# A change to a kernel

A Trainium2 kernel in Tile for eight cores. Each change is traced through the code before it is run; then its result is given, and at the end why.

## The reference

~~~python
import math
import jax, jax.numpy as jnp
from jax import lax
import numpy as np
D_MODEL = 1024
BATCH = 1
SEQ = 1024
DEPTH = 2
GRID_W = 64
N_HEADS = 16
N_KV_HEADS = 4
HEAD_DIM = D_MODEL // N_HEADS
GROUP = N_HEADS // N_KV_HEADS
Q_BLOCK = 128
ROPE_THETA = 10000.0
ATTN_QKV = N_HEADS * HEAD_DIM + 2 * N_KV_HEADS * HEAD_DIM
GLA_HEADS = 4
GLA_DK = D_MODEL // 2 // GLA_HEADS
GLA_DV = D_MODEL // GLA_HEADS
GLA_QK = GLA_HEADS * GLA_DK
GLA_V = GLA_HEADS * GLA_DV
GATE_RANK = 16
GATE_TAU = 16.0
GLA_CHUNK = 64
GLA_IN = 2 * GLA_QK + 2 * GLA_V + 2 * GATE_RANK
D_FF = 4 * D_MODEL
N_MIXERS = 2
N_ATTN = (DEPTH + 1) // 2
N_GLA = DEPTH // 2
EPS = 1e-6
kernel_name = 'hybrid_gqa_axialrope_bigla_sqrelu'
def rmsnorm(x, g):
    x32 = x.astype(jnp.float32)
    y = x32 * lax.rsqrt(jnp.mean(x32 * x32, axis=-1, keepdims=True) + EPS)
    return (y * g.astype(jnp.float32)).astype(x.dtype)
def rope_angles(pos, dim):
    inv = ROPE_THETA ** (-jnp.arange(0, dim, 2, dtype=jnp.float32) / dim)
    ang = pos.astype(jnp.float32)[:, None] * inv[None, :]
    return jnp.cos(ang), jnp.sin(ang)
def apply_rot(x, cos, sin):
    half = x.shape[-1] // 2
    x32 = x.astype(jnp.float32)
    x1, x2 = x32[..., :half], x32[..., half:]
    c = cos[None, :, None, :]
    s = sin[None, :, None, :]
    return jnp.concatenate([x1 * c - x2 * s, x2 * c + x1 * s], axis=-1).astype(x.dtype)
def axial_rope(x, rope):
    cr, sr, cc, sc = rope
    half = HEAD_DIM // 2
    return jnp.concatenate([apply_rot(x[..., :half], cr, sr), apply_rot(x[..., half:], cc, sc)], axis=-1)
def attention_mixer(h, w_qkv, q_g, k_g, w_o, rope):
    B, S, _ = h.shape
    qkv = h @ w_qkv
    q, k, v = jnp.split(qkv, [N_HEADS * HEAD_DIM, (N_HEADS + N_KV_HEADS) * HEAD_DIM], axis=-1)
    q = rmsnorm(q.reshape(B, S, N_HEADS, HEAD_DIM), q_g)
    k = rmsnorm(k.reshape(B, S, N_KV_HEADS, HEAD_DIM), k_g)
    v = v.reshape(B, S, N_KV_HEADS, HEAD_DIM)
    q = axial_rope(q, rope)
    k = axial_rope(k, rope)
    n_blk = S // Q_BLOCK
    qb = jnp.moveaxis(q.reshape(B, n_blk, Q_BLOCK, N_KV_HEADS, GROUP, HEAD_DIM), 1, 0)
    scale = 1.0 / math.sqrt(HEAD_DIM)
    def block(qblk):
        s = jnp.einsum('bqhgd,bkhd->bhgqk', qblk, k, preferred_element_type=jnp.float32) * scale
        p = jax.nn.softmax(s, axis=-1).astype(v.dtype)
        return jnp.einsum('bhgqk,bkhd->bqhgd', p, v)
    o = lax.map(block, qb)
    o = jnp.moveaxis(o, 0, 1).reshape(B, S, N_HEADS * HEAD_DIM)
    return o @ w_o
def gla_chunked(q, k, v, logg):
    B, S, H, DK = q.shape
    DV = v.shape[-1]
    N = S // GLA_CHUNK
    to_c = lambda t: t.reshape(B, N, GLA_CHUNK, H, t.shape[-1]).transpose(0, 3, 1, 2, 4)
    q, k, v, logg = to_c(q), to_c(k), to_c(v), to_c(logg)
    b = jnp.cumsum(logg, axis=3)
    qe = q * jnp.exp(b)
    ke = k * jnp.exp(-b)
    mask = jnp.tril(jnp.ones((GLA_CHUNK, GLA_CHUNK), dtype=bool))
    a = jnp.einsum('bhncd,bhnjd->bhncj', qe, ke)
    a = jnp.where(mask, a, 0.0)
    o_intra = jnp.einsum('bhncj,bhnjv->bhncv', a, v)
    b_last = b[..., -1:, :]
    kd = k * jnp.exp(b_last - b)
    chunk_kv = jnp.einsum('bhncd,bhncv->bhndv', kd, v)
    decay = jnp.exp(b_last[..., 0, :])
    def step(state, inp):
        dec, ckv = inp
        return dec[..., None] * state + ckv, state
    init = jnp.zeros((B, H, DK, DV), jnp.float32)
    _, s_before = lax.scan(step, init, (jnp.moveaxis(decay, 2, 0), jnp.moveaxis(chunk_kv, 2, 0)))
    s_before = jnp.moveaxis(s_before, 0, 2)
    o = o_intra + jnp.einsum('bhncd,bhndv->bhncv', qe, s_before)
    return o.transpose(0, 2, 3, 1, 4).reshape(B, S, H, DV)
def gla_mixer(h, w_in, w_gate_up, b_gate, out_g, w_o):
    B, S, _ = h.shape
    f32 = jnp.float32
    proj = h @ w_in
    q, k, v, r, z = jnp.split(proj, [GLA_QK, 2 * GLA_QK, 2 * GLA_QK + GLA_V, 2 * GLA_QK + 2 * GLA_V], axis=-1)
    q = q.astype(f32).reshape(B, S, GLA_HEADS, GLA_DK) * (GLA_DK ** -0.5)
    k = k.astype(f32).reshape(B, S, GLA_HEADS, GLA_DK)
    v = v.astype(f32).reshape(B, S, GLA_HEADS, GLA_DV)
    z = z.astype(f32).reshape(B, S, 2, GATE_RANK)
    logit = jnp.einsum('bsir,ire->bsie', z, w_gate_up.astype(f32)) + b_gate.astype(f32)
    logg = (jax.nn.log_sigmoid(logit) / GATE_TAU).reshape(B, S, 2, GLA_HEADS, GLA_DK)
    o_f = gla_chunked(q, k, v, logg[:, :, 0])
    flip = lambda t: jnp.flip(t, axis=1)
    o_b = flip(gla_chunked(flip(q), flip(k), flip(v), flip(logg[:, :, 1])))
    o = rmsnorm(o_f + o_b, out_g).reshape(B, S, GLA_V)
    o = o * jax.nn.silu(r.astype(f32))
    return o.astype(h.dtype) @ w_o
def sq_relu_mlp(h, w_in, w_out):
    return jnp.square(jax.nn.relu(h @ w_in)) @ w_out
def setup_float32(seed: int = 0) -> dict:
    key = jax.random.key(0)
    ks = jax.random.split(key, 16)
    nrm = lambda k, shape, fan_in: jax.random.normal(k, shape, jnp.float32) * (fan_in ** -0.5)
    gain = lambda k, shape: 1.0 + 0.05 * jax.random.normal(k, shape, jnp.float32)
    return {
        'x': jax.random.normal(ks[0], (BATCH, SEQ, D_MODEL), jnp.float32),
        'norm_mix': gain(ks[1], (DEPTH, D_MODEL)),
        'norm_mlp': gain(ks[2], (DEPTH, D_MODEL)),
        'attn_w_qkv': nrm(ks[3], (N_ATTN, D_MODEL, ATTN_QKV), D_MODEL),
        'attn_q_norm': gain(ks[4], (N_ATTN, HEAD_DIM)),
        'attn_k_norm': gain(ks[5], (N_ATTN, HEAD_DIM)),
        'attn_w_o': nrm(ks[6], (N_ATTN, N_HEADS * HEAD_DIM, D_MODEL), N_HEADS * HEAD_DIM),
        'gla_w_in': nrm(ks[7], (N_GLA, D_MODEL, GLA_IN), D_MODEL),
        'gla_w_gate_up': nrm(ks[8], (N_GLA, 2, GATE_RANK, GLA_QK), GATE_RANK),
        'gla_b_gate': 0.1 * jax.random.normal(ks[9], (N_GLA, 2, GLA_QK), jnp.float32),
        'gla_out_norm': gain(ks[10], (N_GLA, GLA_DV)),
        'gla_w_o': nrm(ks[11], (N_GLA, GLA_V, D_MODEL), GLA_V),
        'mlp_w_in': nrm(ks[12], (DEPTH, D_MODEL, D_FF), D_MODEL),
        'mlp_w_out': nrm(ks[13], (DEPTH, D_FF, D_MODEL), D_FF),
        'final_norm': gain(ks[14], (D_MODEL,)),
    }
def reference_float32(x, norm_mix, norm_mlp, attn_w_qkv, attn_q_norm, attn_k_norm, attn_w_o,
              gla_w_in, gla_w_gate_up, gla_b_gate, gla_out_norm, gla_w_o,
              mlp_w_in, mlp_w_out, final_norm):
    S = x.shape[1]
    rows = S // GRID_W
    row = jnp.repeat(jnp.arange(rows, dtype=jnp.int32), GRID_W)
    col = jnp.tile(jnp.arange(GRID_W, dtype=jnp.int32), rows)
    cr, sr = rope_angles(row, HEAD_DIM // 2)
    cc, sc = rope_angles(col, HEAD_DIM // 2)
    rope = (cr, sr, cc, sc)
    h = x
    for i in range(DEPTH):
        j = i // N_MIXERS
        hn = rmsnorm(h, norm_mix[i])
        if i % N_MIXERS == 0:
            h = h + attention_mixer(hn, attn_w_qkv[j], attn_q_norm[j], attn_k_norm[j], attn_w_o[j], rope)
        else:
            h = h + gla_mixer(hn, gla_w_in[j], gla_w_gate_up[j], gla_b_gate[j], gla_out_norm[j], gla_w_o[j])
        h = h + sq_relu_mlp(rmsnorm(h, norm_mlp[i]), mlp_w_in[i], mlp_w_out[i])
    return rmsnorm(h, final_norm)
_drawn_inputs = setup_float32
def setup_float32(seed=0):
    import zlib
    import numpy as np
    out = dict(_drawn_inputs(seed))
    spreads = {}
    factors = {'attn_q_norm': 8.0, 'attn_k_norm': 8.0, 'gla_b_gate': 3.001, 'gla_out_norm': 2.938}
    for name, (base, spread) in spreads.items():
        noise = np.random.default_rng([zlib.crc32(name.encode()), seed]).standard_normal(out[name].shape)
        drawn = base * np.exp(spread * noise) if base else spread * noise
        out[name] = __import__('jax').numpy.asarray(drawn.astype(out[name].dtype))
    for name, factor in factors.items():
        out[name] = (out[name] * factor).astype(out[name].dtype)
    return out
def setup_inputs():
    return {k: jnp.asarray(v).astype(jnp.bfloat16) for k, v in setup_float32(0).items()}
def reference(**inputs):
    out = reference_float32(**{k: v.astype(jnp.float32) for k, v in inputs.items()})
    return jax.tree.map(lambda v: v.astype(jnp.bfloat16), out)
~~~

## The kernel

This version passes the check below. Parts that the changes do not touch are left out, as marked.

~~~python
import numpy as np
import ml_dtypes
from concourse import mybir, bass
from concourse.libnrt import PhysicalAddress, get_dma_mask_from_physical, logical_to_physical_core_id
AF = mybir.ActivationFunctionType
OP = mybir.AluOpType
AX = mybir.AxisListType
F32 = mybir.dt.float32
BF = mybir.dt.bfloat16
F16 = mybir.dt.float16
GROUPS = [list(range(8))]
EPS = 1e-6
NBF = ml_dtypes.bfloat16
def input_shard_spec():
    return {"x": (None, ("core_a", "core_b", "hbm"), None)}
def _peers(arm):
    me = arm.logical % 8
    base = arm.logical - me
    out = []
    for r in range(8):
        ph = logical_to_physical_core_id(base + r, arm.node_id_4, trn_type="TRN2")
        out.append((r, PhysicalAddress.from_phys(ph), get_dma_mask_from_physical(arm.pa.phys, ph)))
    return me, out
def _tables():
    t = {}
    eye = np.eye(128, dtype=np.float32)
    perm = np.zeros((128, 128), np.float32)
    sgn = np.zeros(128, np.float32)
    for d in range(128):
        e = d + 16 if (d % 32) < 16 else d - 16
        perm[e, d] = 1.0
        sgn[d] = -1.0 if (d % 32) < 16 else 1.0
    blk = np.zeros((128, 128), np.float32)
    blk[:64, :64] = 1 / 64
    blk[64:, 64:] = 1 / 64
    inv = (np.float32(10000.0) ** (-np.arange(0, 32, 2, dtype=np.float32) / np.float32(32))).astype(np.float32)
    rope = np.zeros((8, 128, 256), np.float32)
    d = np.arange(128)
    isrow = (d % 64) < 32
    for c in range(8):
        pos = c * 128 + np.arange(128)
        p = np.where(isrow[:, None], (pos // 64)[None, :], (pos % 64)[None, :]).astype(np.float32)
        ang = (p * inv[d % 16][:, None]).astype(np.float32)
        rope[c, :, :128] = np.cos(ang)
        rope[c, :, 128:] = np.sin(ang) * sgn[:, None]
    t["rope"] = rope.reshape(1024, 256)
    e64 = np.zeros((128, 128), np.float32)
    e64[:, 64] = 1
    e0 = np.zeros((128, 128), np.float32)
    e0[:, 0] = 1
    t["c16"] = np.concatenate([eye, perm, e64, e0, eye * (-1 / 64)], axis=1).astype(np.float16)
    j = np.arange(128)[:, None]
    c = np.arange(128)[None, :]
    same = (j // 64) == (c // 64)
    s = 1 / 16
    bf_ = s * (same & (j <= c))
    kdf = s * ((j < 64) & (c < 64) & (j > c))[:, :64]
    qsf = s * (j <= c)[:, 64:]
    bb_ = s * (same & (j >= c))
    kdb = s * ((j >= 64) & (j < c))[:, 64:]
    qsb = s * (j >= c)[:, :64]
    tf = np.concatenate([bf_, kdf, qsf], axis=1)
    tb = np.concatenate([bb_, kdb, qsb], axis=1)
    tsf = s * (j > c)
    tsb = s * (j < c)
    t["cbf"] = np.concatenate(
        [eye, blk, np.full((128, 128), 1 / 1024, np.float32), tf, tb, tsf, tsb], axis=1
    ).astype(NBF)
    t["mask"] = np.concatenate([(j <= c), (j >= c)], axis=1).astype(NBF)
    m = np.zeros((8, 7, 8, 2), np.float32)
    for me in range(8):
        for sl in range(7):
            src = (me + 1 + sl) % 8
            for jj in range(8):
                if src < jj < me:
                    m[me, sl, jj, 0] = 1
                if me < jj < src:
                    m[me, sl, jj, 1] = 1
    t["segm"] = np.repeat(m.reshape(8, 1, 112), 128, axis=1).reshape(1024, 112).astype(np.float32)
    return t
def kernel(tc, ins, outs):
    nc = tc.nc
    V, S, T, G = nc.vector, nc.scalar, nc.tensor, nc.gpsimd
    out = outs[0]
    tabs = {k: nc.inline_tensor(v, name="tab_" + k) for k, v in _tables().items()}
    pid_sp = nc.sync.partition_id()
    pid_v = nc.vector.partition_id()
    wp = tc.alloc_tile_pool(name="wp", bufs=10)
    cp = tc.alloc_tile_pool(name="cp", bufs=1)
    pp = tc.alloc_tile_pool(name="pp", bufs=1, space=bass.MemoryType.PSUM)
    ppa = tc.alloc_tile_pool(name="ppa", bufs=1, space=bass.MemoryType.PSUM)
    def psA(dt=F32, shape=(128, 1024)):
        return ppa.tile(list(shape), dt, tag="A", name="psA", bufs=2)
    def psB(dt=F32, shape=(128, 512)):
        return pp.tile(list(shape), dt, tag="B", name="psB", bufs=4)
    def ct(shape, dt, name, bufs=1):
        return cp.tile(list(shape), dt, name=name, tag=name, bufs=bufs)
    wdma = []
    gate = [None]
    DEPTH = 2
    def after(i, j):
        tc.add_manual_dep(i, j.name, mybir.DependencyInfo(mybir.DependencyClass.Sync, mybir.DependencyReason.DATA),
                          reason="order")
    def behind(i, j):
        tc.add_manual_dep(i, j.name, mybir.DependencyInfo(mybir.DependencyClass.NoSync, mybir.DependencyReason.DATA),
                          reason="order")
    def load_w(src):
        t = wp.tile([128, 4096], BF, tag="w", name="w")
        a, n = src.shape[1], src.shape[2]
        v = t[:, : a * n].rearrange("p (a n) -> p a n", a=a)
        i = nc.sync.dma_start(out=v, in_=src).ins
        if len(wdma) >= DEPTH:
            after(i, wdma[-DEPTH])
        if gate[0] is not None:
            after(i, gate[0])
            gate[0] = None
        wdma.append(i)
        return v
    def bc(ap, n):
        return ap.unsqueeze(1).to_broadcast([128, n, ap.shape[-1]])
    ap_ = tc.alloc_tile_pool(name="ap", bufs=1)
    def at(shape, dt, name, bufs=1):
        return ap_.tile(list(shape), dt, name=name, tag=name, bufs=bufs)
    xin = ct([128, 1024], BF, "xin")
    nc.sync.dma_start(out=xin[:], in_=ins["x"][0])
    cbf = ct([128, 1152], BF, "cbf")
    c16 = at([128, 640], F16, "c16")
    gst = ct([16, 128], BF, "gst")
    gst2 = ct([16, 128], BF, "gst2")
    nc.scalar.dma_start(out=cbf[:, 0:128], in_=tabs["cbf"][:, 0:128])
    nc.sync.dma_start(out=gst[:, :], in_=ins["norm_mix"].rearrange("l (k p) -> (l k) p", p=128))
    S.preload_act_table_set("natural_log_exp_and_others")
    nc.scalar.dma_start(out=c16[:], in_=tabs["c16"][:, :])
    qkn = ct([2, 128], BF, "qkn")
    for i, nm in enumerate(("attn_q_norm", "attn_k_norm")):
        nc.gpsimd.dma_start(out=qkn[i:i + 1, :].rearrange("p (a d) -> p a d", a=2),
                            in_=ins[nm][:, :].unsqueeze(1).to_broadcast([1, 2, 64]))
    wqkv = ins["attn_w_qkv"][0].rearrange("(k p) n -> p k n", p=128)
    w_kv = load_w(wqkv[:, :, 1024:1536])
    nc.scalar.dma_start(out=cbf[:, 128:1152], in_=tabs["cbf"][:, 128:1152])
    nc.scalar.dma_start(out=gst2[:, :], in_=ins["norm_mlp"].rearrange("l (k p) -> (l k) p", p=128))
    rope = at([128, 256], F32, "rope")
    nc.sync.dma_start(out=rope[:], in_=tabs["rope"][bass.ds(pid_sp * 128, 128), :])
    w_q = [load_w(wqkv[:, :, t * 512:(t + 1) * 512]) for t in range(2)]
    ident = cbf[:, 0:128]
# ... lines 146 to 152 left out
    identn = c16[:, 512:640]
    epsT = ct([128, 1], F32, "epsT")
    V.memset(epsT[:], EPS)
    def rsqrt(dst, src, tmp, scale=1.0):
        S.activation(tmp, src, AF.Ln, bias=epsT[0:src.shape[0]], scale=scale)
        S.activation(dst, tmp, AF.Exp, scale=-0.5)
    def norm_bc(sq, ps, name):
        for k in range(8):
            T.matmul(ps[:, 0:128], lhsT=onesm, rhs=sq[:, k, :], start=(k == 0), stop=(k == 7))
        tmp = ct([128, 128], F32, "rtmp")
        r = ct([128, 128], F32, name)
        rsqrt(r[:], ps[:, 0:128], tmp[:])
        return r
    ss = ct([128, 4], F32, "ss")
    sqx = ct([128, 8, 128], BF, "sq")
    S.activation(sqx[:].rearrange("p k t -> p (k t)"), xin[:], AF.Square, accum_out=ss[:, 0:1])
    rsqrt(ss[:, 2:3], ss[:, 0:1], ss[:, 1:2], scale=1.0 / 1024)
    xr = at([128, 1024], F16, "xr")
    V.tensor_scalar(xr[:], xin[:], ss[:, 2:3], None, OP.mult)
    gT = ct([128, 32], F32, "gT")
    gmix = [gT[:, 0:8], gT[:, 8:16]]
    gmlp = [gT[:, 16:24], gT[:, 24:32]]
    def gain_cols(dst, src, n):
        gps = psB()
        T.matmul(gps[:, 0:n], lhsT=src, rhs=ident[0:n, 0:n], start=True, stop=True)
        V.tensor_copy(dst, gps[:, 0:n])
    gain_cols(gT[:, 0:16], gst[:, :], 16)
    xnT = at([128, 8, 128], F16, "xnT")
    for hf in range(2):
        xps = psB(F16, (128, 4, 128))
        for k in range(4):
            T.transpose(xps[:, k, :], xr[:, (hf * 4 + k) * 128:(hf * 4 + k + 1) * 128], ident16)
        V.tensor_mul(xnT[:, hf * 4:hf * 4 + 4, :], xps[:], gmix[0][:, hf * 4:hf * 4 + 4].unsqueeze(2).to_broadcast([128, 4, 128]))
    def scaled(hg, src, g):
        for k in range(8):
            G.tensor_scalar(hg[:, k, :], src[:, k, :], g[:, k:k + 1], 0.0, OP.mult, OP.add)
    def outp(acc, w2, src, k0, k1):
        if k1 < 8:
            order = [(d, k) for k in range(k0, k1) for d in range(8)]
        else:
            order = [(d, k) for d in range(8) for k in range(k0, k1)]
        for d, k in order:
            T.matmul(acc[d // 4][:, d % 4, :], lhsT=w2[d // 4][:, k, (d % 4) * 128:(d % 4 + 1) * 128], rhs=src[:, k, :],
                     start=(k == 0 and d % 4 == 0), stop=(k == 7 and d % 4 == 3))
    def residual(acc, hprev, hg, g, hname):
        xg = ct([128, 8, 128], BF, "xg")
        for k in range(8):
            V.scalar_tensor_tensor(xg[:, k, :], acc[k // 4][:, k % 4, :], g[:, k:k + 1], hg[:, k, :], OP.mult, OP.add)
        h = ct([128, 8, 128], F32, hname)
        sq = ct([128, 8, 128], BF, "sq")
        for i in range(2):
            V.tensor_add(h[:, i * 4:i * 4 + 4, :], acc[i][:], hprev[:, i * 4:i * 4 + 4, :])
            S.activation(sq[:, i * 4:i * 4 + 4, :], h[:, i * 4:i * 4 + 4, :], AF.Square)
        return xg, h, sq
# ... lines 207 to 264 left out
    gate[0] = last_mine[0]
    kvall = at([128, 8, 516], F16, "kvall")
    with tc.collective(replica_groups=GROUPS, shared_outs=[kvall[:]], sems=1) as cc:
        inc = cc.remote_dma_broadcast_einops(kvall[:], mine[:], remote_sem=cc.sems[0], repeat="R p f -> S p R f")
        cc.wait_inc(cc.sems[0], inc, acquire=[kvall[:]])
    w_qp = [at([128, 8, 512], BF, "wqp%d" % t) for t in range(2)]
    for t in range(2):
# ... lines 272 to 282 left out
    def kall(g, r0, r1):
        j = g // 2
        return kvall[:, r0:r1, j * 128:(j + 1) * 128]
# ... lines 286 to 290 left out
    def s1(g, i):
        ro = 64 if g % 2 == 0 else 0
        ps = psA()
        for hf in range(2):
            T.matmul(ps[:, hf * 512:(hf + 1) * 512], lhsT=qa[g][:, i, :], rhs=kall(g, hf * 4, hf * 4 + 4),
                     start=True, stop=True)
        V.reduce_max(mz[g % 2][:, i, ro:ro + 1], ps[:], axis=AX.X)
    def mrow(g):
        ro = 64 if g % 2 == 0 else 0
        mr = psB()
        for ii in range(4):
            T.matmul(mr[:, ii * 128:(ii + 1) * 128], lhsT=mz[g % 2][:, ii, :], rhs=identn,
                     start=True, stop=True)
        S.copy(qa[g][ro:ro + 1].rearrange("p i t -> p (i t)"), mr[ro:ro + 1, 0:512])
    pvt = {}
    def s2(g, r):
        ps = psB()
        T.matmul(ps[:], lhsT=kaug[g][:, r * 128:(r + 1) * 128], rhs=qa[g][:].rearrange("p i t -> p (i t)"),
                 start=True, stop=True)
        pt = at([128, 4, 128], F16, "pt", 4)
        S.activation(pt[:].rearrange("p a c -> p (a c)"), ps[:], AF.Exp, scale=0.125)
        return pt
    def pvm(g, r, pt):
        if r == 0:
            pvt[g] = psB(F32, (128, 4, 65))
        pv = pvt[g]
        va = kvall[:, r, 256 + g * 65:256 + (g + 1) * 65]
        for i in range(4):
            T.matmul(pv[:, i, :], lhsT=pt[:, i, :], rhs=va, start=(r == 0 and i == 0), stop=(r == 7 and i == 3))
        if r == 7:
            rec = at([128, 4], F32, "rec", 2)
            V.reciprocal(rec[:], pv[:, :, 64])
            V.tensor_mul(ot[:, g * 256:(g + 1) * 256].rearrange("p (i d) -> p i d", i=4), pv[:, :, 0:64],
                         rec[:].unsqueeze(2).to_broadcast([128, 4, 64]))
    xT = ct([128, 8, 128], BF, "xT")
    sT = ct([128, 8, 128], F16, "sT")
    hgx = ct([128, 8, 128], F32, "hg")
    def transp(dst, src, k, idn, dt):
        tp = psB(dt, (128, 2, 128))
        for kk in range(2):
            T.transpose(tp[:, kk, :], src[:, (k + kk) * 128:(k + kk + 1) * 128], idn)
        S.copy(dst[:, k:k + 2, :], tp[:])
    with tc.manual_schedule(engines={mybir.EngineType.PE}):
# ... lines 334 to 339 left out
        for n in range(16):
# ... lines 341 to 348 left out
            if n % 4 == 3 and g < 3:
                mrow(g + 1)
            if n % 4 == 1 and g >= 1:
                transp(sT, ot, 2 * (g - 1), ident16, F16)
        while pend:
            pvm(*pend.pop(0))
        ppa.release()
        ppc = tc.alloc_tile_pool(name="ppc", bufs=1, space=bass.MemoryType.PSUM, reuse_waits="tile")
        def psC(dt=F32, shape=(128, 512)):
            return ppc.tile(list(shape), dt, tag="C", name="psC", bufs=4)
        for k in (0, 2, 4, 6):
            tp = psC(BF, (128, 2, 128))
            for kk in range(2):
                T.transpose(tp[:, kk, :], xin[:, (k + kk) * 128:(k + kk + 1) * 128], ident)
            S.copy(xT[:, k:k + 2, :], tp[:])
        gain_cols(gT[:, 16:32], gst2[:, :], 16)
        scaled(hgx, xT, gmlp[0])
# ... lines 366 to 371 left out
    def mlp(layer, xg, h, sq, last):
        win = ins["mlp_w_in"][layer].rearrange("(k p) n -> p k n", p=128)
        wout = ins["mlp_w_out"][layer].rearrange("(k p) n -> p k n", p=128)
        st = {}
        pend = []
        def outb(b, wo, hh):
            acc = st["acc"]
            def one(j, d, last_mm):
                if last:
                    T.matmul(acc[d][:], lhsT=hh[:, j, :], rhs=wo[:, j, d * 512:(d + 1) * 512],
                             start=False, stop=last_mm)
                else:
                    T.matmul(acc[d // 4][:, d % 4, :], lhsT=wo[:, j, d * 128:(d + 1) * 128], rhs=hh[:, j, :],
                             start=(b == 0 and j == 0 and d % 4 == 0), stop=last_mm)
            nd = 2 if last else 8
            if b < 7:
                for j in range(4):
                    for d in range(nd):
                        one(j, d, False)
            else:
                for d in range(nd):
                    for j in range(4):
                        one(j, d, j == 3 and (last or d % 4 == 3))
        def evac(b, wo, hp):
            t = ct([128, 4, 128], BF, "mt", 2)
            V.scalar_tensor_tensor(t[:], hp[:], 0.0, bc(st["r"][:], 4), OP.max, OP.mult)
            hh = ct([128, 4, 128], BF, "mh", 3)
            S.activation(hh[:], t[:], AF.Square)
            pend.append((b, wo, hh))
        late = []
        for b in range(8):
            wi = load_w(win[:, :, b * 512:(b + 1) * 512])
            wo = load_w(wout[:, b * 4:(b + 1) * 4, :])
            hp = psB(F32, (128, 4, 128))
            if b == 0:
                for k in range(8):
                    for j in range(4):
                        T.matmul(hp[:, j, :], lhsT=wi[:, k, j * 128:(j + 1) * 128], rhs=xg[:, k, :],
                                 start=(k == 0 and j == 0), stop=(k == 7 and j == 3))
            else:
                for j in range(4):
                    for k in range(8):
                        T.matmul(hp[:, j, :], lhsT=wi[:, k, j * 128:(j + 1) * 128], rhs=xg[:, k, :],
                                 start=(k == 0), stop=(k == 7))
            if b == 0:
                late.append((b, wo, hp))
                continue
            if b == 1:
                st["r"] = norm_bc(sq, psB(), "rm")
                evac(*late.pop())
                if last:
                    hb = ct([128, 8, 128], BF, "xin")
                    G.tensor_copy(hb[:], h[:])
                evac(b, wo, hp)
                continue
            evac(b, wo, hp)
            if b == 2:
                st["acc"] = [psC(F32, (128, 4, 128)) if not last else psC() for _ in range(2)]
                if last:
                    for k in range(8):
                        T.matmul(st["acc"][k // 4][:, (k % 4) * 128:(k % 4 + 1) * 128], lhsT=hb[:, k, :], rhs=ident,
                                 start=(k % 4 == 0), stop=False)
                outb(*pend.pop(0))
            outb(*pend.pop(0))
        outb(*pend.pop(0))
        return st["acc"]
    PE_ORDER = tc.manual_schedule(engines={mybir.EngineType.PE})
    hg1 = ct([128, 8, 128], F32, "hg1")
    scaled(hg1, h1, gmix[1])
    with PE_ORDER:
        acc = mlp(0, x1, h1, sq1, False)
    gp = tc.alloc_tile_pool(name="gp", bufs=1)
    def gt(shape, dt, name, bufs=1):
        return gp.tile(list(shape), dt, name=name, tag=name, bufs=bufs)
    gw = ins["gla_w_in"][0].rearrange("(k p) n -> p k n", p=128)
    wz = gt([128, 8, 64], BF, "wz")
    G.memset(wz[:], 0.0)
    for i in range(2):
        nc.scalar.dma_start(out=wz[:, :, i * 32:i * 32 + 16], in_=gw[:, :, 3072 + i * 16:3088 + i * 16])
    wg = gt([64, 512], BF, "wg")
    for i in range(2):
        nc.scalar.dma_start(out=wg[i * 32:i * 32 + 16, :], in_=ins["gla_w_gate_up"][0, i])
        nc.scalar.dma_start(out=wg[i * 32 + 16:i * 32 + 17, :], in_=ins["gla_b_gate"][0, i:i + 1, :])
    mask = gt([128, 2, 128], BF, "mask")
    nc.scalar.dma_start(out=mask[:].rearrange("p a b -> p (a b)"), in_=tabs["mask"][:, :])
    segm = gt([128, 7, 16], F32, "segm")
    nc.sync.dma_start(out=segm[:].rearrange("p a b -> p (a b)"), in_=tabs["segm"][bass.ds(pid_sp * 128, 128), :])
    gout = gt([128, 256], BF, "gout")
    nc.scalar.dma_start(out=gout[:], in_=ins["gla_out_norm"][0:1, :].to_broadcast([128, 256]))
    gfin = gt([128, 1024], BF, "gfin")
    nc.scalar.dma_start(out=gfin[:], in_=ins["final_norm"][:].unsqueeze(0).to_broadcast([128, 1024]))
    zT = gt([64, 128], F16, "zT")
    G.memset(zT[:], 1.0)
    x2, h2, sq2 = residual(acc, h1, hg1, gmix[1], "h2")
    def proj_tok(ps, w, k0=0, k1=8):
        for k in range(k0, k1):
            T.matmul(ps, lhsT=x2[:, k, :], rhs=w[:, k, :], start=(k == 0), stop=(k == 7))
    def proj_t(w, dst, sc):
        ps = psB(F32, (128, 4, 128))
        for h in range(4):
            for k in range(8):
                T.matmul(ps[:, h, :], lhsT=w[:, k, h * 128:(h + 1) * 128], rhs=x2[:, k, :],
                         start=(k == 0), stop=(k == 7))
        V.scalar_tensor_tensor(dst[:], ps[:], sc, bc(r2[:], 4), OP.mult, OP.mult)
    w_k = load_w(gw[:, :, 512:1024])
    w_v = [load_w(gw[:, :, 1024 + t * 512:1536 + t * 512]) for t in range(2)]
    w_r = [load_w(gw[:, :, 2048 + t * 512:2560 + t * 512]) for t in range(2)]
    w_qg = load_w(gw[:, :, 0:512])
    w_go = [load_w(ins["gla_w_o"][0].rearrange("(k p) n -> p k n", p=128)[:, :, t * 512:(t + 1) * 512]) for t in range(2)]
    dE = gt([128, 2, 4, 256], F32, "dE")
    dN = gt([128, 2, 4, 128], F32, "dN")
    kE = gt([128, 2, 512], F32, "kE")
    ltot = gt([128, 2, 4], F32, "ltot")
    kseg = gt([128, 2, 512], BF, "kseg")
    lg = gt([128, 2, 512], BF, "lg")
    vb = gt([128, 1024], BF, "vb")
    st = gt([128, 2, 1024], BF, "st")
    kr = gt([128, 4, 128], F32, "kr")
    qr = gt([128, 4, 128], F32, "qr")
    rtk = gt([128, 1], F32, "rtk")
    rtkt = gt([128, 1], F32, "rtkt")
    lall = gt([128, 8, 8], F32, "lall")
    land = ct([128, 7, 1024], BF, "land")
    with tc.manual_schedule(engines={mybir.EngineType.PE}):
        zp = psB()
        kp = psB()
        for k in range(8):
            T.matmul(zp[0:64, 0:128], lhsT=wz[:, k, :], rhs=x2[:, k, :], start=(k == 0), stop=(k == 7))
            proj_tok(kp[:], w_k, k, k + 1)
        r2 = norm_bc(sq2, psC(), "r2")
        rps = psC()
        for k in range(8):
            T.matmul(rps[:, 0:1], lhsT=sq2[:, k, :], rhs=onesm[:, 0:1], start=(k == 0), stop=(k == 7))
        rsqrt(rtk[:], rps[:, 0:1], rtkt[:])
        for i in range(2):
# ... lines 507 to 519 left out
        for t in range(2):
            S.activation(vb[:, t * 512:(t + 1) * 512], vps[t][:], AF.Copy, scale=rtk[:])
        proj_t(w_qg, qr, 128 ** -0.5)
        tot = psC()
        for i in range(2):
# ... lines 525 to 527 left out
            V.scalar_tensor_tensor(kseg[:, i, :], kp[:], rtk[:], kE[:, i, :], OP.mult, OP.mult)
            c0 = 255 if i == 0 else 192
            for h in range(4):
                T.matmul(tot[:, i * 4 + h:i * 4 + h + 1], lhsT=lg[:, i, h * 128:(h + 1) * 128],
                         rhs=tmat[i][:, c0:c0 + 1], start=(i == 0 and h == 0), stop=(i == 1 and h == 3))
        V.tensor_copy(ltot[:].rearrange("p a b -> p (a b)"), tot[:, 0:8])
        hg2 = ct([128, 8, 128], F32, "hg")
        scaled(hg2, h2, gmlp[1])
        with tc.collective(replica_groups=GROUPS, shared_outs=[lall[:]], sems=1) as cc:
            inc = cc.remote_dma_broadcast_einops(lall[:], ltot[:].rearrange("p a b -> p (a b)"), remote_sem=cc.sems[0],
                                                 repeat="R p f -> S p R f")
            cc.wait_inc(cc.sems[0], inc, acquire=[lall[:]])
        rpp = [psB() for _ in range(2)]
        proj_tok(rpp[0][:], w_r[0])
        for i in range(2):
            for hp in range(2):
                sp_ = psC(F32, (128, 2, 256))
                for h in range(2):
                    hh = hp * 2 + h
                    T.matmul(sp_[:, h, :], lhsT=kseg[:, i, hh * 128:(hh + 1) * 128], rhs=vb[:, hh * 256:(hh + 1) * 256],
                             start=(h == 0), stop=(h == 1))
                f = sp_[:].rearrange("p h v -> p (h v)")
                if hp == 0:
                    V.tensor_copy(st[:, i, 0:512], f)
                else:
                    S.copy(st[:, i, 512:1024], f)
        with tc.collective(replica_groups=GROUPS, shared_outs=[land[:]], sems=1) as cc:
            for arm in tc.SwitchCoreId([mybir.EngineType.Pool]):
                me, ps = _peers(arm)
                far = ps[(me + 4) % 8][2]
                near = 0xFFFF & ~far
                pieces = {far: [], near: []}
                for dlt in (4, 5, 3, 2, 6, 1, 7):
                    r, pa, msk = ps[(me + dlt) % 8]
                    pieces[far if msk == far else near].append(
                        ([st[:, 0 if r > me else 1, :]],
                         [bass.Dst(land[:, (me - r - 1) % 8, :], rid=pa.rid, pnc=pa.pnc, write_sem=cc.sems[0].sem)]))
                cc.remote_dma_fused([bass.RemoteDMATransfer(dma_engine_mask=m, pieces=p) for m, p in pieces.items()])
            cc.wait_inc(cc.sems[0], 56, acquire=[land[:]])
        probe = gt([1, 8], BF, "probe")
        gate[0] = G.tensor_copy(probe[:], land[0:1, 6, 0:8]).ins
        proj_tok(rpp[1][:], w_r[1])
        for i in range(2):
            for hp in range(2):
                bp = psC(F32, (128, 2, 256))
                for h in range(2):
                    hh = hp * 2 + h
                    T.matmul(bp[:, h, :], lhsT=lg[:, i, hh * 128:(hh + 1) * 128], rhs=tmat[i],
                             start=(h == 0), stop=(h == 1))
                S.activation(dE[:, i, hp * 2:hp * 2 + 2], bp[:], AF.Exp)
                lastdn = S.activation(dN[:, i, hp * 2:hp * 2 + 2], bp[:, :, 0:128], AF.Exp, scale=-1.0).ins
        proj_t(w_k, kr, 1.0)
        AB = [(0, 64), (64, 128)]
        qe = gt([128, 2, 4, 128], BF, "qe")
        ke = gt([128, 2, 4, 128], BF, "ke")
        kx = gt([128, 2, 4, 128], BF, "kx")
        qs = gt([128, 8, 128], BF, "qs")
        for i in range(2):
            (a0, a1), (b0, b1) = AB if i == 0 else AB[::-1]
            V.tensor_mul(qe[:, i], qr[:], dE[:, i, :, 0:128])
            V.tensor_mul(ke[:, i], kr[:], dN[:, i])
            V.tensor_mul(kx[:, i, :, a0:a1], kr[:, :, a0:a1], dE[:, i, :, 128:192])
            S.copy(kx[:, i, :, b0:b1], ke[:, i, :, b0:b1])
            q4 = qs[:, (1 - i) * 4:(2 - i) * 4, :]
            V.tensor_mul(q4[:, :, b0:b1], qr[:, :, b0:b1], dE[:, i, :, 192:256])
            S.copy(q4[:, :, a0:a1], qe[:, i, :, a0:a1])
        wx = gt([128, 7, 4, 16], F32, "wx")
        l16 = lall[:].rearrange("p r (d h) -> p h (r d)", h=4)
        for s in range(7):
            V.tensor_mul(wx[:, s], segm[:, s, :].unsqueeze(1).to_broadcast([128, 4, 16]), l16)
        ws = gt([128, 7, 4], F32, "ws")
        V.tensor_reduce(ws[:], wx[:], axis=AX.X, op=OP.add)
        wse = gt([128, 7, 4], F32, "wse")
        wsi = S.activation(wse[:], ws[:], AF.Exp).ins
        qx = gt([128, 7, 4, 128], BF, "qx")
        for s in range(7):
            off = nc.s_assert_within((pid_v + (s + 1)) >> 3, 0, 1) * 4
            V.tensor_mul(qx[:, s], qs[:, bass.ds(off, 4), :], wse[:, s, :].unsqueeze(2).to_broadcast([128, 4, 128]))
        aT = gt([128, 4, 128], BF, "aT")
        am = [gt([128, 4, 128], BF, "am%d" % i) for i in range(2)]
        for i in range(2):
            ps = psC(F32, (128, 4, 128))
            (a0, a1), (b0, b1) = AB if i == 0 else AB[::-1]
            for h in range(4):
                T.matmul(ps[:, h, a0:a1], lhsT=ke[:, i, h, :], rhs=qe[:, i, h, a0:a1], start=(h == 0), stop=False)
                T.matmul(ps[:, h, b0:b1], lhsT=kx[:, i, h, :], rhs=qe[:, i, h, b0:b1], start=False, stop=(h == 3))
            V.tensor_mul(am[i][:], ps[:], bc(mask[:, i, :], 4))
        V.tensor_add(aT[:], am[0][:], am[1][:])
        og = gt([128, 4, 256], BF, "og")
        sil = gt([128, 1024], BF, "sil")
        for t in range(2):
            sil_i = S.activation(sil[:, t * 512:(t + 1) * 512], rpp[t][:], AF.Silu, scale=rtk[:]).ins
            behind(sil_i, wsi)
            behind(sil_i, lastdn)
        pre = S.preload_act_table_set("natural_log_exp_and_others").ins
        behind(pre, sil_i)
        V.tensor_mul(og[:], sil[:].rearrange("p (h v) -> p h v", h=4), bc(gout[:], 4))
        oss = gt([128, 4], F32, "oss")
        orr = gt([128, 4], F32, "orr")
        ort = gt([128, 4], F32, "ort")
        ob = gt([128, 1024], BF, "ob")
        sTb = ct([128, 8, 128], BF, "sT")
        def inter(hp):
            op = psB(F32, (128, 2, 256))
            for h in range(2):
                hh = hp * 2 + h
                T.matmul(op[:, h, :], lhsT=aT[:, hh, :], rhs=vb[:, hh * 256:(hh + 1) * 256], start=(h == 0), stop=False)
            for h in range(2):
                hh = hp * 2 + h
                for s in range(7):
                    T.matmul(op[:, h, :], lhsT=qx[:, s, hh, :], rhs=land[:, s, hh * 256:(hh + 1) * 256],
                             start=False, stop=(s == 6 and h == 1))
            for h in range(2):
                hh = hp * 2 + h
                osq = gt([128, 256], BF, "osq", 2)
                behind(S.activation(osq[:], op[:, h, :], AF.Square, accum_out=oss[:, hh:hh + 1]).ins, pre)
            c = slice(hp * 2, hp * 2 + 2)
            rsqrt(orr[:, c], oss[:, c], ort[:, c], scale=1.0 / 256)
            for h in range(2):
                hh = hp * 2 + h
                V.scalar_tensor_tensor(ob[:, hh * 256:(hh + 1) * 256], op[:, h, :], orr[:, hh:hh + 1], og[:, hh, :],
                                       OP.mult, OP.mult)
        inter(0)
        inter(1)
# ... lines 652 to 658 left out
    x3, h3, sq3 = residual(acc, h2, hg2, gmlp[1], "h1")
    with tc.manual_schedule(engines={mybir.EngineType.PE}):
        fin = mlp(1, x3, h3, sq3, True)
    fss = gt([128, 2], F32, "fss")
    for t in range(2):
        fsq = gt([128, 512], BF, "fsq", 2)
        S.activation(fsq[:], fin[t][:], AF.Square, accum_out=fss[:, t:t + 1])
    fs1 = gt([128, 1], F32, "fs1")
    V.tensor_add(fs1[:], fss[:, 0:1], fss[:, 1:2])
    frt = gt([128, 1], F32, "frt")
    fr = gt([128, 1], F32, "fr")
    rsqrt(fr[:], fs1[:], frt[:], scale=1.0 / 1024)
    fo = gt([128, 1024], BF, "fo")
    for t in range(2):
        V.scalar_tensor_tensor(fo[:, t * 512:(t + 1) * 512], fin[t][:], fr[:], gfin[:, t * 512:(t + 1) * 512], OP.mult, OP.mult)
    with tc.collective(replica_groups=GROUPS, shared_outs=[land[:]], sems=7) as cc:
        for arm in tc.SwitchCoreId([mybir.EngineType.Pool]):
            me, ps = _peers(arm)
            r, pa, msk = ps[0]
            if me:
                cc.remote_dma(land[:, me - 1, :], fo[:], remote_sem=cc.sems[me - 1],
                              pid=pa.pnc, routing_id=pa.rid, dma_engine_mask=msk)
            else:
                cc.wait_entry_barrier(synchronizes=[land[:]])
                for r in range(1, 8):
                    cc.wait_inc(cc.sems[r - 1], 16 if r < 4 else 8, acquire=[land[:, r - 1, :]])
    nc.sync.dma_start(out=out[0, 0:128, :], in_=fo[:])
    for r in range(1, 8):
        nc.sync.dma_start(out=out[0, r * 128:(r + 1) * 128, :], in_=land[:, r - 1, :])
    gp.release()
    ppc.release()
    pp.release()
    cp.release()
    wp.release()
~~~

## The check

Each version is built for the chip and then run in the instruction-level simulator with its race detector on. The run must end, and the outputs must be finite and agree with the reference within bounds. A version can fail by a data race, a semaphore race, a deadlock, NaN or inf, wrong values, a read of memory that it has not written, or a refusal by the build. The simulator fills memory that was never written with NaN and refuses most reads of bytes that still belong to an earlier tile. Tile gives a tile its slot at its first write; tiles of one tag take their slots in the order in which the code first writes them, while other ready work may be reordered; a deadlock over slots is found when the kernel is built. The race detector takes semaphore waits and drains, with what follows from them, as order. Queue order serves between TensorE's matmuls and transposes, except in the row-tile case below; on another engine it does not order a compute instruction's write after an earlier compute instruction's read, whatever the distance. It also counts as data races, when nothing orders them, two engines on one PSUM bank and 32-partition quadrant, reads included; two matmuls from different row tiles of one tiling mode into one bank and quadrant; and two Pool instructions in which different Q7 cores both read or both write the same 16 partitions, the cores being counted from each operand's start partition. A wait on an engine's compute instruction covers its earlier compute instructions. Most reads of SBUF or PSUM bytes last written under another tensor's name are refused, padding included.

## Change 1, to the kernel above

~~~diff
--- before.py
+++ after.py
@@ -67,16 +67,17 @@
         [eye, blk, np.full((128, 128), 1 / 1024, np.float32), tf, tb, tsf, tsb], axis=1
     ).astype(NBF)
     t["mask"] = np.concatenate([(j <= c), (j >= c)], axis=1).astype(NBF)
-    m = np.zeros((8, 7, 8, 2), np.float32)
+    m = np.zeros((8, 8, 8, 2), np.float32)
     for me in range(8):
-        for sl in range(7):
-            src = (me + 1 + sl) % 8
+        for src in range(8):
             for jj in range(8):
                 if src < jj < me:
-                    m[me, sl, jj, 0] = 1
+                    m[me, src, jj, 0] = 1
                 if me < jj < src:
-                    m[me, sl, jj, 1] = 1
-    t["segm"] = np.repeat(m.reshape(8, 1, 112), 128, axis=1).reshape(1024, 112).astype(np.float32)
+                    m[me, src, jj, 1] = 1
+    own = np.where(np.eye(8) > 0, -1e4, 0.0).astype(np.float32)
+    m = np.concatenate([m.reshape(8, 128), own], axis=1)
+    t["segm"] = np.repeat(m.reshape(8, 1, 136), 128, axis=1).reshape(1024, 136).astype(np.float32)
     return t
 def kernel(tc, ins, outs):
     nc = tc.nc
@@ -85,7 +86,8 @@
     tabs = {k: nc.inline_tensor(v, name="tab_" + k) for k, v in _tables().items()}
     pid_sp = nc.sync.partition_id()
     pid_v = nc.vector.partition_id()
-    wp = tc.alloc_tile_pool(name="wp", bufs=10)
+    pid_g = nc.gpsimd.partition_id()
+    wp = tc.alloc_tile_pool(name="wp", bufs=12)
     cp = tc.alloc_tile_pool(name="cp", bufs=1)
     pp = tc.alloc_tile_pool(name="pp", bufs=1, space=bass.MemoryType.PSUM)
     ppa = tc.alloc_tile_pool(name="ppa", bufs=1, space=bass.MemoryType.PSUM)
@@ -454,8 +456,9 @@
         nc.scalar.dma_start(out=wg[i * 32 + 16:i * 32 + 17, :], in_=ins["gla_b_gate"][0, i:i + 1, :])
     mask = gt([128, 2, 128], BF, "mask")
     nc.scalar.dma_start(out=mask[:].rearrange("p a b -> p (a b)"), in_=tabs["mask"][:, :])
-    segm = gt([128, 7, 16], F32, "segm")
-    nc.sync.dma_start(out=segm[:].rearrange("p a b -> p (a b)"), in_=tabs["segm"][bass.ds(pid_sp * 128, 128), :])
+    segt = gt([128, 136], F32, "segt")
+    segm = segt[:, 0:128].rearrange("p (a b) -> p a b", a=8)
+    nc.sync.dma_start(out=segt[:], in_=tabs["segm"][bass.ds(pid_sp * 128, 128), :])
     gout = gt([128, 256], BF, "gout")
     nc.scalar.dma_start(out=gout[:], in_=ins["gla_out_norm"][0:1, :].to_broadcast([128, 256]))
     gfin = gt([128, 1024], BF, "gfin")
@@ -491,7 +494,10 @@
     rtk = gt([128, 1], F32, "rtk")
     rtkt = gt([128, 1], F32, "rtkt")
     lall = gt([128, 8, 8], F32, "lall")
-    land = ct([128, 7, 1024], BF, "land")
+    def ring(name):
+        return wp.tile([128, 4096], BF, tag="w", name=name)
+    st8 = [ring("st8")[:].rearrange("p (r f) -> p r f", r=8) for _ in range(2)]
+    land = [ring("land")[:].rearrange("p (r f) -> p r f", r=8) for _ in range(2)]
     with tc.manual_schedule(engines={mybir.EngineType.PE}):
         zp = psB()
         kp = psB()
@@ -539,33 +545,23 @@
             cc.wait_inc(cc.sems[0], inc, acquire=[lall[:]])
         rpp = [psB() for _ in range(2)]
         proj_tok(rpp[0][:], w_r[0])
-        for i in range(2):
-            for hp in range(2):
+        for hp in range(2):
+            for i in range(2):
                 sp_ = psC(F32, (128, 2, 256))
                 for h in range(2):
                     hh = hp * 2 + h
                     T.matmul(sp_[:, h, :], lhsT=kseg[:, i, hh * 128:(hh + 1) * 128], rhs=vb[:, hh * 256:(hh + 1) * 256],
                              start=(h == 0), stop=(h == 1))
                 f = sp_[:].rearrange("p h v -> p (h v)")
-                if hp == 0:
-                    V.tensor_copy(st[:, i, 0:512], f)
-                else:
-                    S.copy(st[:, i, 512:1024], f)
-        with tc.collective(replica_groups=GROUPS, shared_outs=[land[:]], sems=1) as cc:
-            for arm in tc.SwitchCoreId([mybir.EngineType.Pool]):
-                me, ps = _peers(arm)
-                far = ps[(me + 4) % 8][2]
-                near = 0xFFFF & ~far
-                pieces = {far: [], near: []}
-                for dlt in (4, 5, 3, 2, 6, 1, 7):
-                    r, pa, msk = ps[(me + dlt) % 8]
-                    pieces[far if msk == far else near].append(
-                        ([st[:, 0 if r > me else 1, :]],
-                         [bass.Dst(land[:, (me - r - 1) % 8, :], rid=pa.rid, pnc=pa.pnc, write_sem=cc.sems[0].sem)]))
-                cc.remote_dma_fused([bass.RemoteDMATransfer(dma_engine_mask=m, pieces=p) for m, p in pieces.items()])
-            cc.wait_inc(cc.sems[0], 56, acquire=[land[:]])
-        probe = gt([1, 8], BF, "probe")
-        gate[0] = G.tensor_copy(probe[:], land[0:1, 6, 0:8]).ins
+                (V.tensor_copy if i == 0 else S.copy)(st[:, i, hp * 512:(hp + 1) * 512], f)
+            for r in range(8):
+                eng, pid = (G, pid_g) if r >= 6 else (V, pid_v)
+                d = nc.s_assert_within((pid + (8 - r)) >> 3, 0, 1)
+                eng.tensor_copy(st8[hp][:, r, :], st[:, bass.ds(d, 1), hp * 512:(hp + 1) * 512].rearrange("p a f -> p (a f)"))
+            with tc.collective(replica_groups=GROUPS, shared_outs=[land[hp]], sems=1) as cc:
+                inc = cc.remote_dma_broadcast_einops(land[hp], st8[hp], remote_sem=cc.sems[0], rearrange="R P S F -> S P R F")
+                cc.wait_inc(cc.sems[0], inc, acquire=[land[hp]])
+                gate[0] = cc.last_trigger.ins
         proj_tok(rpp[1][:], w_r[1])
         for i in range(2):
             for hp in range(2):
@@ -591,19 +587,20 @@
             q4 = qs[:, (1 - i) * 4:(2 - i) * 4, :]
             V.tensor_mul(q4[:, :, b0:b1], qr[:, :, b0:b1], dE[:, i, :, 192:256])
             S.copy(q4[:, :, a0:a1], qe[:, i, :, a0:a1])
-        wx = gt([128, 7, 4, 16], F32, "wx")
+        wx = gt([128, 8, 4, 16], F32, "wx")
         l16 = lall[:].rearrange("p r (d h) -> p h (r d)", h=4)
-        for s in range(7):
-            V.tensor_mul(wx[:, s], segm[:, s, :].unsqueeze(1).to_broadcast([128, 4, 16]), l16)
-        ws = gt([128, 7, 4], F32, "ws")
+        V.tensor_mul(wx[:], segm.unsqueeze(2).to_broadcast([128, 8, 4, 16]),
+                     l16.unsqueeze(1).to_broadcast([128, 8, 4, 16]))
+        ws = gt([128, 8, 4], F32, "ws")
         V.tensor_reduce(ws[:], wx[:], axis=AX.X, op=OP.add)
-        wse = gt([128, 7, 4], F32, "wse")
+        wse = gt([128, 8, 4], BF, "wse")
+        V.tensor_add(ws[:], ws[:], segt[:, 128:136].unsqueeze(2).to_broadcast([128, 8, 4]))
         wsi = S.activation(wse[:], ws[:], AF.Exp).ins
-        qx = gt([128, 7, 4, 128], BF, "qx")
-        for s in range(7):
-            off = nc.s_assert_within((pid_v + (s + 1)) >> 3, 0, 1) * 4
-            V.tensor_mul(qx[:, s], qs[:, bass.ds(off, 4), :], wse[:, s, :].unsqueeze(2).to_broadcast([128, 4, 128]))
-        aT = gt([128, 4, 128], BF, "aT")
+        qx = gt([128, 8, 4, 128], BF, "qx")
+        for s in range(8):
+            eng, pid = (G, pid_g) if s in (2, 5) else (V, pid_v)
+            off = nc.s_assert_within((pid + (7 - s)) >> 3, 0, 1) * 4
+            eng.tensor_mul(qx[:, s], qs[:, bass.ds(off, 4), :], wse[:, s, :].unsqueeze(2).to_broadcast([128, 4, 128]))
         am = [gt([128, 4, 128], BF, "am%d" % i) for i in range(2)]
         for i in range(2):
             ps = psC(F32, (128, 4, 128))
@@ -612,7 +609,6 @@
                 T.matmul(ps[:, h, a0:a1], lhsT=ke[:, i, h, :], rhs=qe[:, i, h, a0:a1], start=(h == 0), stop=False)
                 T.matmul(ps[:, h, b0:b1], lhsT=kx[:, i, h, :], rhs=qe[:, i, h, b0:b1], start=False, stop=(h == 3))
             V.tensor_mul(am[i][:], ps[:], bc(mask[:, i, :], 4))
-        V.tensor_add(aT[:], am[0][:], am[1][:])
         og = gt([128, 4, 256], BF, "og")
         sil = gt([128, 1024], BF, "sil")
         for t in range(2):
@@ -631,12 +627,14 @@
             op = psB(F32, (128, 2, 256))
             for h in range(2):
                 hh = hp * 2 + h
-                T.matmul(op[:, h, :], lhsT=aT[:, hh, :], rhs=vb[:, hh * 256:(hh + 1) * 256], start=(h == 0), stop=False)
+                for i in range(2):
+                    T.matmul(op[:, h, :], lhsT=am[i][:, hh, :], rhs=vb[:, hh * 256:(hh + 1) * 256],
+                             start=(h == 0 and i == 0), stop=False)
             for h in range(2):
                 hh = hp * 2 + h
-                for s in range(7):
-                    T.matmul(op[:, h, :], lhsT=qx[:, s, hh, :], rhs=land[:, s, hh * 256:(hh + 1) * 256],
-                             start=False, stop=(s == 6 and h == 1))
+                for s in range(8):
+                    T.matmul(op[:, h, :], lhsT=qx[:, s, hh, :], rhs=land[hp][:, s, h * 256:(h + 1) * 256],
+                             start=False, stop=(s == 7 and h == 1))
             for h in range(2):
                 hh = hp * 2 + h
                 osq = gt([128, 256], BF, "osq", 2)
@@ -671,20 +669,22 @@
     fo = gt([128, 1024], BF, "fo")
     for t in range(2):
         V.scalar_tensor_tensor(fo[:, t * 512:(t + 1) * 512], fin[t][:], fr[:], gfin[:, t * 512:(t + 1) * 512], OP.mult, OP.mult)
-    with tc.collective(replica_groups=GROUPS, shared_outs=[land[:]], sems=7) as cc:
+    fin8 = [ring("fin8")[:].rearrange("p (r f) -> p r f", r=4) for _ in range(2)]
+    with tc.collective(replica_groups=GROUPS, shared_outs=fin8, sems=7) as cc:
         for arm in tc.SwitchCoreId([mybir.EngineType.Pool]):
             me, ps = _peers(arm)
             r, pa, msk = ps[0]
             if me:
-                cc.remote_dma(land[:, me - 1, :], fo[:], remote_sem=cc.sems[me - 1],
+                cc.remote_dma(fin8[me // 4][:, me % 4, :], fo[:], remote_sem=cc.sems[me - 1],
                               pid=pa.pnc, routing_id=pa.rid, dma_engine_mask=msk)
             else:
-                cc.wait_entry_barrier(synchronizes=[land[:]])
+                cc.wait_entry_barrier(synchronizes=fin8)
                 for r in range(1, 8):
-                    cc.wait_inc(cc.sems[r - 1], 16 if r < 4 else 8, acquire=[land[:, r - 1, :]])
-    nc.sync.dma_start(out=out[0, 0:128, :], in_=fo[:])
-    for r in range(1, 8):
-        nc.sync.dma_start(out=out[0, r * 128:(r + 1) * 128, :], in_=land[:, r - 1, :])
+                    cc.wait_inc(cc.sems[r - 1], 16 if r < 4 else 8, acquire=[fin8[r // 4][:, r % 4, :]])
+    with tc.If(pid_sp == 0):
+        nc.sync.dma_start(out=out[0, 0:128, :], in_=fo[:])
+        for r in range(1, 8):
+            nc.sync.dma_start(out=out[0, r * 128:(r + 1) * 128, :], in_=fin8[r // 4][:, r % 4, :])
     gp.release()
     ppc.release()
     pp.release()
~~~

### Trace

1. Hunks in order.
 - `_tables`: `m` goes from [8,7,8,2] to [8,8,8,2], indexed by source rank. `own` [8,8] is appended, so a row is 136 wide.
 - `pid_g` is added; pool `wp` goes from 10 to 12 slots of 8 KiB.
 - `segm` becomes a view of `segt` [128,136].
 - `land` leaves `cp`; two `st8` and two `land` tiles join tag "w".
 - State exchange: loops are swapped to hp outside, `st8` is packed by V and G, there are two broadcasts, and `gate[0]` becomes a trigger. The fused transfer and `probe` go.
 - Weights: `wx`, `ws`, `wse` (now BF) and `qx` have 8 sources; two `qx` products go to Pool.
 - `aT` goes; `inter` multiplies both `am` tiles and eight `land` rows.
 - The final gather lands in `fin8` (tag "w"); output DMAs sit under `tc.If(pid_sp == 0)`.

2. Table. `m.reshape(8, 128)` gives 8 sources × 16, with index jj*2+direction inside. `np.concatenate` gives [8,136], and the repeat gives 1024 × 136. The DMA of `tabs["segm"][bass.ds(pid_sp * 128, 128), :]` fills all 136 columns of `segt`. `segm` is columns 0:128 seen as [128,8,16], and `segt[:, 128:136]` is `own`. Every byte read has that DMA as its writer, under the name segt.

3. Does packing choose the right direction? `d = (pid + (8 - r)) >> 3`. For pid 0: r=0 gives 1, r=1 gives 7>>3=0, r=7 gives 0. For pid 4: r=4 gives 1, r=5 gives 0. For pid 7: r=7 gives 1, r=0 gives 15>>3=1. So d is 0 exactly when r > me, as the removed `0 if r > me else 1` had it, and the asserted range 0..1 holds. The access `st[:, bass.ds(d, 1), ...]` flattens a dimension of count 1 with 512 contiguous elements, the same width as `st8[hp][:, r, :]`.

4. Is the exchange mapped consistently? `"R P S F -> S P R F"` sends row S of sender R to row R of receiver S. Both views are [128,8,512], so row s of `land[hp]` is source s, columns hp*512 onward. On the reader, `off = ((pid + (7 - s)) >> 3) * 4`: pid 4 gives s=3 → 8>>3 → 4, s=4 → 0, s=7 → 0. `q4` puts i=0 (forward) at rows 4:8, so s < me picks forward. That matches a sender with r > me sending `st` index 0. The directions agree.

5. Own row s = me: `m` is zero there, since neither `src < jj < me` nor `me < jj < src` can hold. So `ws` is 0 before the add and -1e4 after. Exp gives 0, and `land` row me holds a finite state from the self delivery, which the `kvall` exchange also relies on when all eight rows are read. 0 × finite adds nothing; NaN is not produced.

6. New `wx` operands: `segm.unsqueeze(2)` has free steps [16,8],[0,4],[1,16]. `l16` has h step 1 and (r d) step 4 with count 16, since r steps 8 and d steps 4, so it merges. With a leading broadcast it is three free dimensions; the Trainium skill's three-pattern tensor-tensor layout has 3-D patterns, partitions being counted apart. The reduction over the last axis gives [128,8,4]. `wse` in BF is an activation output, not an accumulation, and the product was already rounded to BF in `qx`. Error is about 2^-9 relative, small.

7. Pool legality: `G.tensor_copy` and `G.tensor_mul` read and write SBUF only, partitions 0 to 127 from start 0. Each Q7 core therefore meets only its own 16 partitions, so the Pool overlap rule is not met. V writes r=0..5 and G r=6,7 of one `st8`, in disjoint columns. In `qx`, G writes s=2 and 5, also disjoint. Each offset uses a register of its own engine (`pid_g` or `pid_v`). Tile's semaphores order the readers.

8. Slots of tag "w". First writes in code order: eight GLA weights (`w_k`, two `w_v`, two `w_r`, `w_qg`, two `w_go`), then st8[0], land[0], st8[1], land[1]. That is 12, equal to the ring. Do these four wait for something behind them? Slots other than the eight belonged to MLP 0 weights, whose readers precede `residual`. MLP 1's first `wi` needs a thirteenth tile: `w_v`, `w_qg` or `w_k` is freed by matmuls that precede it in the PE order, and none needs `wi`. No slot cycle.

9. `gate[0]` makes the first MLP 1 load wait for the second trigger. The trigger depends on `st8[1]`, not on any later load, so it closes forward. Can a load overwrite `st8` while its send still reads? The slot's release depends on all accessors, the send included; Tile issues the semaphores. Peers write `land` only through the collective with `shared_outs=[land[hp]]`, and `wait_inc` acquires it before the matmuls read.

10. Pool order: the hp=0 wait needs every core's hp=0 trigger only. No core's hp=0 trigger follows an hp=1 one, so no ring of cores forms. The hp=0 and hp=1 collectives have an arrival semaphore each; `inc` comes from the call.

11. PSUM: four `sp_` tiles still rotate in tag C, each with one reader, V for i=0 or S for i=1. In `inter`, `start=(h == 0 and i == 0)` clears the bank's bits once. h=0,i=1 adds; h=1,i=0 finds clear bits at columns 256:512 and overwrites, then i=1 adds. Eight sources follow, with stop at s=7,h=1. The linear sum replaces `aT` exactly up to rounding.

12. Space, per partition. `wp` is 12 × 8192 = 98304. Printed `cp` tiles come to about 36.5 KB without `land`; printed `gp` tiles to about 69 KB, `dE` 8192 and `qx` 8192 the largest. Together this is about 204000 against about 212,800. Left-out lines may add tiles, so the total is not complete; net growth is about 2.3 KiB (+16384 ring, −14336 land, `qx` +1024 against `aT` −1024, small rest).

13. Final gather: me=1 writes fin8[0] row 1, me=4 fin8[1] row 0, me=7 fin8[1] row 3. Core 0 acquires the same rows, `r // 4` and `r % 4`. Row 0 of fin8[0] is unwritten and never read, as r starts at 1. On other cores `fin8` is never written, and `tc.If(pid_sp == 0)` keeps them from reading it. The block holds only SP DMAs and its value lives on SP. Core 0 alone gathers the full result, as before, so skipped outputs elsewhere were not the gathered answer.

14. Weighing: no certain fault follows. The riskiest new access is peers writing `land` and `fin8` in recycled weight slots; `shared_outs` with the entry barrier closes it. Remaining doubts are the builder's handling of `cc.last_trigger` and the If, and the incomplete space total. The version is expected to pass.

Verdict before the run: it passes the check (chance of passing: 76 in 100).

### Result

The version passed the check.

## Why change 1 passed

A near version gave wrong values:

~~~text
AssertionError: relative error 2.281379e-01 > 2e-2
assert 0.22813789448205432 < 0.02
~~~

From that version to this one:

~~~diff
--- before.py
+++ after.py
@@ -600,5 +600,5 @@
         for s in range(8):
             eng, pid = (G, pid_g) if s in (2, 5) else (V, pid_v)
-            off = nc.s_assert_within((pid + (7 - s)) >> 3, 0, 1) * -4 + 4
+            off = nc.s_assert_within((pid + (7 - s)) >> 3, 0, 1) * 4
             eng.tensor_mul(qx[:, s], qs[:, bass.ds(off, 4), :], wse[:, s, :].unsqueeze(2).to_broadcast([128, 4, 128]))
         am = [gt([128, 4, 128], BF, "am%d" % i) for i in range(2)]
~~~

The two versions differ only in `off`, which this change rewrites because it reindexes `qx` by absolute source rank. `q4 = qs[:, (1 - i) * 4:(2 - i) * 4, :]` puts the forward queries (i=0) at rows 4:8 and the backward ones at 0:4. The printed `off` is `((pid + (7 - s)) >> 3) * 4`. On pid 4, s=3 gives 8>>3=1, so off 4; s=5 gives 6>>3=0, so off 0. Earlier sources thus meet the forward query. The packing agrees: for r > me, `(pid + (8 - r)) >> 3` is 0 and picks `st` index 0, the forward state. The row s = me gets off 0, but its weight is exp(-1e4) = 0, so the choice there does not matter.

The near version had `* -4 + 4`. On pid 4 it gives off 0 for s=3 and off 4 for s=5. Every nonzero weight then multiplies the opposite direction's query, and the states arriving in `land` stay as packed. All values stay finite, in bounds and written, so only the comparison speaks: relative error 2.281379e-01 against 2e-2. The deciding rule comes from the code: query, state and weight for a source must name one direction.

On a chip. No chip run of this version is shown, and a pass in the simulator leaves that open.

The trace in hindsight. No step's conclusion proved false here. Step 4 decided it: it ran `off` for pid 4 and matched the rows of `q4` to the sender's `st` index, the very line in which the near version differs; step 3 fixed the other half. Step 5 closes the own row. Step 14 ranks recycled `land` and `fin8` slots above this line, and its entry barrier for `land` is not printed; that part is a guess. Step 10 speaks of a wait in Pool order; `cc.wait_inc` makes later accesses of the acquired buffer wait, and the step's conclusion stands. Step 12's total holds: the printed tiles recount to 203744 of about 212,800 bytes unpadded, or 204000 with each tile padded to 32 bytes, and to 2352 bytes of unpadded growth, with left-out lines open. The result settles the space, `cc.last_trigger` and the If for this check.

To carry over. When a change reindexes per-source data from relative slots to absolute ranks, evaluate each computed offset for one source below, equal to and above the core's own rank, and match it to the layout of the buffer it indexes and to the sender's choice.
